# A change to a kernel

A Trainium2 kernel in raw Bass. Each change is traced through the code before it is run; then its result is given, and at the end why.

## The inputs

From the reference program:

~~~python
D_MODEL = 1024
BATCH = 1
SEQ = 256
DEPTH = 4
N_MIXERS = 3
N_A = (DEPTH + 2) // 3
N_B = (DEPTH + 1) // 3
N_C = DEPTH // 3
N_HEADS = 16
HEAD_DIM = D_MODEL // N_HEADS
D_FF = ((8 * D_MODEL // 3 + 127) // 128) * 128
ROPE_THETA = 500000.0
ROT_DIM = HEAD_DIM // 4
Q_BLOCK = 128
EPS = 1e-6
NEG = -1e30
MOBA_BLOCK = 256
MOBA_TOPK = 3
MOBA_Q_CHUNK = 32
MLA_Q_RANK = 384
MLA_KV_RANK = 256
MLA_NOPE = 64
MLA_ROPE = 32
MLA_V = 64
MLA_IN = MLA_Q_RANK + MLA_KV_RANK + MLA_ROPE
DEPTH_2 = 2
HEAD_DIM_2 = 64
DA_HEADS = 4
DA_QK = HEAD_DIM_2
DA_V = 2 * HEAD_DIM_2
DA_WIDTH = DA_HEADS * DA_V
ROT_DIM_2 = HEAD_DIM_2 // 4
SC_WIDTH = 256
SC_GROUPS = 4
CONV_W = 3
GLA_HEADS = 4
GLA_DK = 32
GLA_DV = 64
GLA_KW = GLA_HEADS * GLA_DK
GLA_VW = GLA_HEADS * GLA_DV
GLA_GATE_RANK = 16
GLA_GATE_TEMP = 16.0
GLA_CHUNK = 64
MIX_WIDTH = DA_WIDTH + SC_WIDTH + GLA_VW
IN_WIDTH = 3088
PEER_HEADS = 8
PEER_NKEYS = 128
PEER_EXPERTS = PEER_NKEYS * PEER_NKEYS
PEER_HALF = 128
PEER_TOPK = 16
def setup_inputs(seed=0):
    out = dict(first_inputs(seed))
    for name, value in second_inputs(seed + 1).items():
        if name != "x":
            out[name + "_2"] = value
    return out
def setup_inputs(seed=0):
    import zlib
    import numpy as np
    out = dict(_drawn_inputs(seed))
    spreads = {}
    factors = {'mla_q_norm': 8.0,
     'mla_kv_norm': 5.017,
     'diff_norm_2': 4.348,
     'gla_b_gate_2': 2.971,
     'gla_norm_2': 6.99,
     'norm_ffn_2': 7.541}
    for name, (base, spread) in spreads.items():
        noise = np.random.default_rng([zlib.crc32(name.encode()), seed]).standard_normal(out[name].shape)
        drawn = base * np.exp(spread * noise) if base else spread * noise
        out[name] = __import__('jax').numpy.asarray(drawn.astype(out[name].dtype))
    for name, factor in factors.items():
        out[name] = (out[name] * factor).astype(out[name].dtype)
    return out
~~~

## The kernel

This version passes the check below. Parts that the changes do not touch are left out, as marked.

~~~python
import math
from contextlib import ExitStack
import numpy as np
import concourse.bass as bass
from concourse import mybir
F32 = mybir.dt.float32
U32 = mybir.dt.uint32
I32 = mybir.dt.int32
F32R = mybir.dt.float32r
ALU = mybir.AluOpType
ACT = mybir.ActivationFunctionType
AX = mybir.AxisListType.X
P = 128
D = 1024
TOK = 256
TT = TOK // P
KT = D // P
HEADS = 16
# ... lines 19 to 22 left out
FFN_STEPS = D_FF // FFN_STEP
# ... lines 24 to 36 left out
PK_HEADS, NKEYS, TOPK = 8, 128, 16
EXPERTS = NKEYS * NKEYS
PICKS = PK_HEADS * TOPK
GSLOTS, GCOLS = 4, 512
DSLOTS, DROWS = 2, 256
ROWSLOTS = GSLOTS * KT * GCOLS // D
# ... lines 43 to 48 stand in the diff
class Phase:
    def __init__(self, kind, i=None, j=None, which=None, gain=None, last=None):
        self.kind, self.i, self.j, self.which, self.gain, self.last = kind, i, j, which, gain, last
# ... lines 52 to 66 left out
RAISES = {
# ... lines 68 to 72 left out
    "ffn": dict(wide=2 * FFN_STEPS, wide_read=2 * FFN_STEPS, silu=2 * FFN_STEPS,
                gated=2 * FFN_STEPS, hid_hi=2 * FFN_STEPS, deep=FFN_STEPS, half_deep=1, resid=4, wide_hi=2 * FFN_STEPS,
                wide_lo=2 * FFN_STEPS, deep_hi=FFN_STEPS, deep_lo=FFN_STEPS),
# ... lines 76 to 78 left out
    "moba": dict(wide_hi=12, wide_lo=12, wide=12, wide_read=12, deep=4, half_deep=1, resid=4, rotated=1, turned=8, moved_even=4,
                 moved_odd=4, scores=HEADS, masked=HEADS, row_max=HEADS, exps=HEADS,
                 probs=HEADS, probs_T=HEADS, weights=HEADS, mixed=HEADS, mixed_read=HEADS),
    "mla": dict(wide=18, wide_read=18, deep=4, half_deep=1, resid=4, rotated=3, mean_square=1, rstd=1,
                turned=20, moved_even=10, moved_odd=10,
# ... lines 84 to 94 stand in the diff
    for i in range(DEPTH):
        phases += [Phase("norm_split", gain=("norm_ffn1", i)), Phase("ffn", which=1, i=i),
# ... lines 97 to 105 left out
    for n, ph in enumerate(phases):
        ph.n = n
        ph.at = dict(total)
        for name, count in RAISES[ph.kind].items():
            total[name] = total.get(name, 0) + count
    return phases
def build(nc, A, out, stop=None):
    phases = plan()[:stop]
    ctx = ExitStack()
    with ctx:
        def sb(name, shape, dt=F32):
            return ctx.enter_context(nc.sbuf_tensor(name, shape, dt))
# ... lines 118 to 121 left out
        row_ring = wide_ring[:].rearrange("p a b c -> p (a b c)").rearrange("p (n d) -> p n d", d=D)
        resid = sb("resid", [P, TT, D])
        xn = sb("xn", [P, TT, D])
        xT = sb("xT", [P, KT, TOK])
# ... lines 126 to 135 left out
        def cut(at, *shape):
            n = int(np.prod(shape))
            assert at + n <= 18432, (at, shape)
            v = arena[:, at:at + n]
            names = " ".join("abcd"[:len(shape)])
            if len(shape) == 1:
                return v
            return v.rearrange(f"p ({names}) -> p {names}",
                               **{x: s for x, s in zip("abcd", shape)})
# ... lines 145 to 179 left out
        m2_tmp = cut(14592, 2, 512)
# ... lines 181 to 203 stand in the diff
        mask_T = sb("mask_T", [P, TRI])
# ... lines 205 to 208 left out
        iota16 = sb("iota16", [P, TOPK])
# ... lines 210 to 221 left out
        minus_lam = sb("minus_lam", [P, DEPTH2])
# ... lines 223 to 228 stand in the diff
        S = {name: sem(name) for name in (
# ... lines 230 to 261 left out
            "rotated",
# ... lines 263 to 274 stand in the diff
            "diag_in", "diag_exp", "diag_ready", "diag_mm",
# ... lines 276 to 284 left out
        wide_in = [sem(f"wide_in{i}") for i in range(GSLOTS)]
        deep_in = [sem(f"deep_in{i}") for i in range(DSLOTS)]
        gain_in = [sem(f"gain_in{i}") for i in range(2)]
        row_in = [sem(f"row_in{i}") for i in range(ROWSLOTS)]
        def seen(count):
            return max(count, 0)
        class Chain:
# ... lines 292 to 297 left out
            def enter(self, r, per):
                self.start, self.per, self.passed = self.n, per, r * per
            def leave(self, passes):
                assert self.n == self.start + self.per
                self.n, self.passed = self.start + passes * self.per, 0
        def half_panel(ph, panel, j):
            if ph.kind == "ffn":
                return panel.rearrange("p k (u j m) -> p k u j m", u=2, j=2)[:, :, :, j]
# ... lines 306 to 311 stand in the diff
            if ph.kind == "sb":
                return of("sb", A["sb_w_qkv"][ph.j], KT, xT)
# ... lines 314 to 337 left out
        pk_groups = [[pk_keys[:, m]] for m in range(2)]
        def turned_to(ph, g):
# ... lines 340 to 348 left out
                return MLA_QK, ml_T[0:MLA_QK, g - 4], 512
# ... lines 350 to 358 stand in the diff
                if n % 2 != (0 if name == "moved_even" else 1):
                    continue
                parts, dst, cols = turned_to(ph, g)
                eng.wait_ge(S["turned"], seen(n + 1))
                src = work[n % 4][0:parts, 0:cols]
                if len(dst.shape) == 3:
                    src = src.rearrange("p (a b) -> p a b", a=dst.shape[1])
                op(dst, src).then_inc(S[name], 1)
        wide_dmas, n = [], [0] * GSLOTS
        for ph in phases:
# ... lines 369 to 380 left out
        def _(sp):
# ... lines 382 to 396 left out
            for ph in phases:
                if ph.kind == "ffn":
# ... lines 399 to 417 left out
                    else:
                        for s in range(head, FFN_STEPS):
# ... lines 420 to 426 stand in the diff
                                     w.rearrange("(k p) n -> p k n", p=P)[:, :, c0:c0 + n])]
# ... lines 428 to 431 left out
            last = phases[-1]
            if last.kind == "norm_final":
                sp.wait_ge(S["normed"], last.at["normed"] + 2)
                src = xn
            else:
                sp.wait_ge(S["resid"], last.at.get("resid", 0) + RAISES[last.kind].get("resid", 0))
                src = resid
            sp.dma_start(out[0].rearrange("(t p) d -> p t d", p=P), src[:]).then_inc(S["stored"], 16)
            sp.wait_ge(S["stored"], 16)
        @block.tensor
        def _(pe):
# ... lines 443 to 451 left out
            def split_mm(o, w, x, start, stop):
                mm(o, w[0], x[0], start=start, stop=False, skip_group_check=True)
                mm(o, w[0], x[1], start=False, stop=False, skip_group_check=True)
                return mm(o, w[1], x[0], start=False, stop=stop, skip_group_check=True)
            def split_products(ph):
                for k, (_, _, _, _, _, layout) in enumerate(panels(ph)):
                    for j in range(2):
                        pe.wait_ge(S["wide_lo"], ph.at["wide_lo"] + 2 * k + j + 1)
                        t = ph.at["wide"] + 2 * k + j
                        pe.wait_ge(S["wide_read"], t - 3)
                        for i in range(2):
                            for c in range(KT):
                                if layout == "T":
                                    left = [w[:, j, c, i] for w in (wide_hi, wide_lo)]
                                    right = [x[:, c] for x in (x_hi, x_lo)]
                                else:
                                    left = [x[:, c, i * P:(i + 1) * P] for x in (x_hi, x_lo)]
                                    right = [w[:, j, c].rearrange("p u m -> p (u m)")
                                             for w in (wide_hi, wide_lo)]
                                ins = split_mm(work[t % 4][:, i * TOK:(i + 1) * TOK], left, right,
                                               c == 0, c == KT - 1)
                        ins.then_inc(S["wide"], 1)
# ... lines 474 to 517 left out
            def turn_groups(ph, first, groups):
                for g, tiles in enumerate(groups):
                    n = ph.at["turned"] + first + g
                    pe.wait_ge(S["moved_even" if n % 2 == 0 else "moved_odd"], seen((n - 4) // 2 + 1))
                    for i, src in enumerate(tiles):
                        ins = nc.tensor.transpose(work[n % 4][0:src.shape[1], i * P:(i + 1) * P],
                                                  src, ident[:])
                    ins.then_inc(S["turned"], 1)
# ... lines 526 to 672 left out
            def parallel_mixer(ph):
# ... lines 674 to 724 left out
                for u in range(2 * DA_HEADS + 3):
# ... lines 726 to 730 left out
                    if u >= 3 and u % 2 == 1:
# ... lines 732 to 737 left out
                        mm(o[:, P:256], w[:, P:TOK], v[:, 0], start=True, stop=False,
                           skip_group_check=True)
                        mm(o[:, P:256], w[:, TOK:TRI], v[:, 1], start=False, stop=True,
                           skip_group_check=True).then_inc(S["mixed"], 1)
                pe.wait_ge(S["rotated"], at["rotated"] + 2)
                turn_groups(ph, 4, m2_out_groups)
                pe.wait_ge(S["moved_even"], at["moved_even"] + 4)
                pe.wait_ge(S["moved_odd"], at["moved_odd"] + 4)
# ... lines 746 to 766 stand in the diff
                 "moba": block_attention, "mla": latent_attention, "mix2": parallel_mixer,
                 "peer": product_keys}[ph.kind](ph)
        @block.scalar
        def _(act):
            chain = Chain(act, "act_chain")
            A_ = nc.scalar.activation
            def move(dst, src):
# ... lines 774 to 780 left out
            act.dma_start(resid[:], A["x"][0].rearrange("(t p) d -> p t d", p=P)).then_inc(S["x_in"], 16)
# ... lines 782 to 784 left out
            for i in range(DEPTH2):
# ... lines 786 to 790 left out
                for c in range(2):
                    param(conv_taps[:, i, c], A["conv_w_2"][i].rearrange("j (c p) -> c p j", p=P)[c])
            param(gate_bias[:], A["gla_b_gate_2"].rearrange("l p -> p l"))
# ... lines 794 to 800 stand in the diff
                       accum_out=small[:, t:t + 1]).then_inc(S["square_sum"], 1)
                if ph.kind == "norm":
                    move_turned(act, ph, range(4), move, "moved_even")
                elif ph.kind == "norm_split":
# ... lines 805 to 807 left out
                    for g in range(4):
                        n = ph.at.get("turned", 0) + g
                        act.wait_ge(S["turned"], n + 1)
                        t, half = g // 2, g % 2
                        A_(x_hi[:, 4 * half:4 * half + 4, t * P:(t + 1) * P],
                           work[n % 4][:, :].rearrange("p (a b) -> p a b", a=4),
                           ACT.Copy).then_inc(S["x_hi"], 1)
                    if ph.n + 1 < len(phases):
                        wide_half(phases[ph.n + 1], 0, 1)
            def projections(ph):
                for s in range(1, len(panels(ph))):
                    wide_half(ph, s, 0)
                    wide_half(ph, s, 1)
# ... lines 821 to 826 left out
            def wide_half(ph, s, j, r=None):
                g = ph.at.get("wide", 0) // 2 + s
                need = 16 * wide_dmas[g]
                act.wait_ge(wide_in[g % GSLOTS], need if r is None else r * 32 + need)
                need = ph.at.get("wide", 0) + 2 * (s - 1) + j + 1
                if r is None:
                    act.wait_ge(S["wide"], seen(need))
                else:
                    act.wait_ge(S["wide"], r * 8 + need)
                A_(wide_hi[:, j], half_panel(ph, wide_ring[:, g % GSLOTS], j),
                   ACT.Copy).then_inc(S["wide_hi"], 1)
# ... lines 838 to 922 left out
            def take(ph, turn):
# ... lines 924 to 941 left out
                    dst = m2_v[:, j]
# ... lines 943 to 948 stand in the diff
                l = m2_la[:, 1]
                chain(A_(l, m2_la[:, 0], ACT.Abs))
                chain(A_(l, l, ACT.Exp, scale=-1.0))
                A_(l, l, ACT.Ln, bias=1.0).then_inc(S["decay_l"], 1)
                for t in range(TT):
# ... lines 954 to 956 left out
                    A_(d, d, ACT.Exp).then_inc(S["diag_exp"], 1)
                act.wait_ge(S["qs_in"], i + 1)
                A_(m2_la[:, 2], m2_la[:, 2], ACT.Exp).then_inc(S["qs_exp"], 1)
                take(ph, 6)
                take(ph, 7)
                for n in range(1, 2 * NSUB):
# ... lines 963 to 966 left out
                    A_(k, k, ACT.Exp, scale=-1.0).then_inc(S["ks_exp"], 1)
# ... lines 968 to 972 left out
                act.wait_ge(S["wide_read"], ph.at["wide_read"] + 6)
# ... lines 974 to 976 left out
                for u in range(2 * DA_HEADS + 1):
                    if u < 2 * DA_HEADS:
                        act.wait_ge(S["probs_T"], seen(ph.at.get("probs_T", 0) + u // 2))
# ... lines 980 to 1004 stand in the diff
                 "peer": product_keys}[ph.kind](ph)
        @block.vector
        def _(dve):
            V = nc.vector
            chain = Chain(dve, "dve_chain")
            def move(dst, src):
                return V.tensor_copy(dst, src)
            def wide_half(ph, s, j, r=None):
                need = ph.at.get("wide_hi", 0) + 2 * s + j + 1
                dve.wait_ge(S["wide_hi"], need if r is None else r * 8 + need)
                slot = (ph.at.get("wide", 0) // 2 + s) % GSLOTS
                V.tensor_tensor(wide_lo[:, j], half_panel(ph, wide_ring[:, slot], j),
                                wide_hi[:, j].bitcast(F32), ALU.subtract
                                ).then_inc(S["wide_lo"], 1)
            def split_projections(ph):
                wide_half(ph, 0, 1)
                n_panels = len(panels(ph))
                for k in range(n_panels):
                    for j in range(2):
# ... lines 1024 to 1032 stand in the diff
                            rows, c = ((sb_v, c - 16) if ph.kind == "sb" else
                                       (mo_qk, c) if k < 4 else (mo_v, c - 16))
                            dst, b = rows[:, :, c * P:(c + 2) * P], b.rearrange("p (t n) -> p t n", t=TT)
                        V.tensor_copy(dst, b).then_inc(S["wide_read"], 1)
# ... lines 1037 to 1058 left out
                        V.tensor_copy(dst, b[:, 0:n]).then_inc(S["wide_read"], 1)
# ... lines 1060 to 1314 left out
            def parallel_mixer(ph):
# ... lines 1316 to 1452 left out
                dve.wait_ge(S["mixed"], at.get("mixed", 0) + DA_HEADS)
# ... lines 1454 to 1460 left out
                V.tensor_scalar(small[:, 40:48], small[:, 32:40], 1.0 / DA_V, EPS, ALU.mult,
                                ALU.add).then_inc(S["mean_square"], 1)
# ... lines 1463 to 1467 left out
                V.tensor_tensor(o8, o8, diff_gain[:, i].unsqueeze(1).to_broadcast([P, 8, DA_V]),
# ... lines 1469 to 1583 stand in the diff
                 "peer": product_keys}[ph.kind](ph)
        @block.gpsimd
        def _(pool):
            G = nc.gpsimd
# ... lines 1588 to 1600 left out
            G.affine_select(out=ident[:], in_=ident[:], pattern=[[-1, P]], compare_op=ALU.not_equal,
                            fill=1.0, base=0, channel_multiplier=1).then_inc(S["identity"], 1)
# ... lines 1603 to 1627 left out
            def power(ph, k, dst, src):
# ... lines 1629 to 1667 stand in the diff
                        power(ph, t, small[:, 4 + t:5 + t], small[:, 2 + t:3 + t])
                    k = norms.index(ph)
# ... lines 1670 to 1700 left out
~~~

## The check

Each version is built for the chip and then run in the instruction-level simulator with its race detector on. The run must end, and the outputs must be finite and agree with the reference within bounds. A version can fail by a data race, a semaphore race, a deadlock, NaN or inf, wrong values, a read of memory that it has not written, or a refusal by the build. The simulator fills memory that was never written with NaN and refuses most reads of bytes that still belong to an earlier tile.

## Change 1, to the kernel above

~~~diff
--- before.py
+++ after.py
@@ -43,6 +43,25 @@
 SPLIT = ("ffn", "sb", "moba", "peer")
 NORMS = ("norm", "norm_split", "norm_final")
 BURST = 16
+STEPS = TT * PK_HEADS
+def on_tensor(step):
+    return range(1, BURST, 2) if step < STEPS - 2 else range(1, BURST, 4)
+GATHERS = [("u", 0)]
+for _step in range(1, STEPS):
+    GATHERS += [("u", _step), ("v", _step - 1)]
+GATHERS += [("v", STEPS - 1)]
+def count_rows():
+    used, mixed, after = 0, 0, {}
+    for table, step in GATHERS:
+        for n in range(BURST):
+            if table == "v" and n in on_tensor(step):
+                mixed += 1
+                after[table, step, n] = ("row_mixed", mixed)
+            else:
+                used += 1
+                after[table, step, n] = ("row_used", used)
+    return used, mixed, after
+ROWS_USED, ROWS_MIXED, ROW_AFTER = count_rows()
 FREQS = [16, ROPE, 16]
 FREQ_AT = [0, 8, 24]
 NFREQ = 32
@@ -84,11 +103,10 @@
                 scores=HEADS, masked=HEADS, row_max=HEADS, exps=HEADS,
                 probs=HEADS, probs_T=HEADS, weights=HEADS, mixed=HEADS, mixed_read=HEADS),
     "mix2": dict(wide=14, wide_read=14, deep=4, half_deep=1, resid=4, rotated=2, mean_square=2, rstd=2,
-                 turned=8, moved_even=4, moved_odd=4,
+                 turned=10, moved_even=5, moved_odd=5,
                  scores=8, masked=8, row_max=8, exps=8, probs=8, probs_T=4, weights=4,
                  mixed=4, mixed_read=4),
-    "peer": dict(wide_hi=8, wide_lo=8, wide=8, wide_read=8, turned=2, moved_even=1, moved_odd=1, key_scores=8,
-                 key_scores_read=8, row_used=4 * PICKS),
+    "peer": dict(wide_hi=8, wide_lo=8, wide=8, wide_read=8, resid=4),
 }
 def plan():
     phases = []
@@ -181,23 +199,11 @@
         m2_mixT = xT
         m2_qsb = xn[:, 0, :].rearrange("p (n h i) -> p n h i", h=GLA_HEADS, i=SUB)
         m2_ks = xn[:, 1, :].rearrange("p (n t) -> p n t", t=TOK)
-        pk_qT = cut(0, 16, TOK)
-        pk_keys, pk_keysT = cut(4096, 2, P), cut(4352, 2, P)
-        pk_v, pk_i = cut(4608, 16, TOPK), cut(4864, 16, TOPK).bitcast(U32)
-        pk_if = cut(5120, 16, TOPK)
-        pk_sc, pk_ci = cut(5376, PK_HEADS, TOPK), cut(5504, PK_HEADS, TOPK).bitcast(U32)
-        pk_den, pk_dots = cut(5632, PK_HEADS), cut(5664, 2, BURST)
-        pk_S = cut(6144, TT, 16, NKEYS)
-        pk_hot = cut(10240, PK_HEADS * TOPK, TOPK)
-        pk_ab, pk_abu = cut(12288, 2, PICKS), cut(12544, 2, PICKS).bitcast(U32)
-        pk_e, pk_gate = cut(12800, 2, PICKS), cut(13056, TT, PICKS)
-        pk_dot, pk_coef = cut(13312, PICKS), cut(13440, PICKS)
-        pk_idx = cut(13568, TT, PICKS).bitcast(U32)
-        pk_burst = cut(13824, 2, BURST).bitcast(U32)
-        head_S, head_v = cut(13856, 2, NKEYS), cut(14112, 2, TOPK)
-        head_i = cut(14144, 2, TOPK).bitcast(U32)
-        head_sc, head_ci = cut(14176, TOPK), cut(14192, TOPK).bitcast(U32)
-        pk_cands = cut(14336, PK_HEADS, TOPK * TOPK)
+        pk_S = cut(0, PK_HEADS, TT, 2, NKEYS)
+        pk_q = cut(4096, 2, 2, TOK)
+        pk_cands = cut(5120, TOPK * TOPK)
+        pk_hot = cut(5376, 2 * TOPK, TOPK)
+        pk_diag = xT[:].rearrange("p c t -> p (c t)").rearrange("p (b n m) -> p b n m", b=2, n=BURST // 2)
         ident = sb("ident", [P, P])
         ones = sb("ones", [P, P])
         later = sb("later", [P, P])
@@ -223,6 +229,24 @@
         conv_taps = sb("conv_taps", [P, DEPTH2, 2, 3])
         gate2 = sb("gate2", [GLA_RANK, DEPTH2, P])
         gate_bias = sb("gate_bias", [P, DEPTH2])
+        pk_keys = sb("pk_keys", [P, 2, P])
+        pk_keysT = sb("pk_keysT", [P, 2, P])
+        pk_v = sb("pk_v", [P, 2, TOPK])
+        pk_i = sb("pk_i", [P, 2, TOPK], U32)
+        pk_if = sb("pk_if", [P, 2, TOPK])
+        pk_sc = sb("pk_sc", [P, 2, TOPK])
+        pk_ci = sb("pk_ci", [P, TOPK], U32)
+        pk_abu = sb("pk_abu", [P, 2, TOPK], U32)
+        pk_ab = sb("pk_ab", [P, 2, TOPK])
+        pk_e = sb("pk_e", [P, 2, TOPK])
+        pk_idx = sb("pk_idx", [P, STEPS, TOPK], U32)
+        pk_neg = sb("pk_neg", [P, 2])
+        pk_gate = sb("pk_gate", [P, 4, TOPK])
+        pk_den = sb("pk_den", [P, 4])
+        pk_rden = sb("pk_rden", [P, 1])
+        pk_dot = sb("pk_dot", [P, 2, BURST])
+        pk_gelu = sb("pk_gelu", [P, 2, BURST])
+        pk_coef = sb("pk_coef", [P, 2, BURST])
         bank = [ctx.enter_context(nc.psum_tensor(f"bank{i}", [P, 512], F32)) for i in range(8)]
         acc = [[bank[0], bank[1]], [bank[2], bank[3]]]
         work = bank[4:8]
@@ -263,12 +287,15 @@
             "key_scores",
             "key_scores_read",
             "row_used",
+            "row_mixed",
+            "pick_stage",
+            "scored",
             "picked",
-            "dots_moved",
-            "row_asked",
-            "numbers",
+            "gate_exp",
             "gelu",
-            "gate_exp_in", "gate_exp",
+            "rden",
+            "coef",
+            "diag_made",
             "decay_x", "decay_l",
             "gate_mm",
             "running",
@@ -306,6 +333,9 @@
             return panel.rearrange("p k (j u m) -> p k j u m", u=2, j=2)[:, :, j]
         def ds(at, n):
             return bass.ds(at, n)
+        def row_at(ph, n):
+            slot = (ph.at["wide"] // 2 + n // 4) % GSLOTS
+            return row_ring[:, 4 * slot + n % 4]
         def panels(ph):
             def of(kind, w, kt, src):
                 return [(w, kt, src, c0, n, lay) for c0, n, lay in panels_of(kind)]
@@ -350,9 +380,11 @@
             if ph.kind == "mix2":
                 if g < 4:
                     return P, m2_qkT[:, 2 * g:2 * g + 2].rearrange("p c t -> p (c t)"), 512
+                if g >= 8:
+                    return P, pk_keysT[:, g - 8], P
                 c, n = ((0, 2), (2, 2), (6, 1), (7, 1))[g - 4]
                 return P, m2_mixT[:, c:c + n].rearrange("p c t -> p (c t)"), n * TOK
-            return P, pk_keysT[:, g], P
+            raise ValueError(ph.kind)
         def move_turned(eng, ph, groups, op, name):
             for g in groups:
                 n = ph.at.get("turned", 0) + g
@@ -420,7 +452,8 @@
                             step(s, s)
                 elif ph.kind in ("sb", "moba", "mla", "mix2", "peer"):
                     if ph.kind == "mix2" and ph.i > 0:
-                        sp.wait_ge(S["row_used"], ph.at["row_used"])
+                        sp.wait_ge(S["row_used"], ROWS_USED * ph.i)
+                        sp.wait_ge(S["row_mixed"], ROWS_MIXED * ph.i)
                     for k, (w, kt, _, c0, n, _) in enumerate(panels(ph)):
                         def cols(slot, w=w, kt=kt, c0=c0, n=n):
                             return [(wide_ring[:, slot, 0:kt, 0:n],
@@ -746,21 +779,46 @@
                 pe.wait_ge(S["conv_done"], i + 1)
                 for k in range(4):
                     out_product(ph, k, m2_mixT)
+                pe.wait_ge(S["keys_in"], 32 * (i + 1))
+                turn_groups(ph, 8, pk_groups)
             def product_keys(ph):
-                split_products(ph)
-                pe.wait_ge(S["keys_in"], 32 * (ph.i + 1))
-                pe.wait_ge(S["wide_read"], ph.at["wide_read"] + 8)
-                turn_groups(ph, 0, pk_groups)
-                pe.wait_ge(S["moved_even"], ph.at["moved_even"] + 1)
-                pe.wait_ge(S["moved_odd"], ph.at["moved_odd"] + 1)
-                for n in range(8):
-                    t, g = n // 4, n % 4
-                    pe.wait_ge(S["key_scores_read"], seen(8 * ph.i + n - 3 if n > 3 else 0))
-                    for i in range(4):
-                        c = 4 * g + i
-                        ins = mm(work[n % 4][:, i * P:(i + 1) * P], pk_qT[:, c, t * P:(t + 1) * P],
-                                 pk_keysT[:, c % 2], start=True, stop=True, skip_group_check=True)
+                at, i = ph.at, ph.i
+                mixer = phases[ph.n - 2].at
+                pe.wait_ge(S["moved_even"], mixer["moved_even"] + 5)
+                pe.wait_ge(S["moved_odd"], mixer["moved_odd"] + 5)
+                for h in range(PK_HEADS):
+                    j = h % 2
+                    pe.wait_ge(S["wide_lo"], at["wide_lo"] + h + 1)
+                    pe.wait_ge(S["wide_read"], at["wide_read"] + max(h - 1, 0))
+                    for m in range(2):
+                        for c in range(KT):
+                            ins = split_mm(work[j][:, m * TOK:(m + 1) * TOK],
+                                           [w[:, j, c, m] for w in (wide_hi, wide_lo)],
+                                           [x[:, c] for x in (x_hi, x_lo)], c == 0, c == KT - 1)
+                    ins.then_inc(S["wide"], 1)
+                    pe.wait_ge(S["wide_read"], at["wide_read"] + h + 1)
+                    pe.wait_ge(S["key_scores_read"], seen(PK_HEADS * i + h - 1 if h > 1 else PK_HEADS * i))
+                    for t in range(TT):
+                        for m in range(2):
+                            o = work[2 + j][:, (2 * t + m) * P:(2 * t + m + 1) * P]
+                            ins = mm(o, pk_q[:, j, m, t * P:(t + 1) * P], pk_keysT[:, m], start=True,
+                                     stop=True, skip_group_check=True)
                     ins.then_inc(S["key_scores"], 1)
+                made = 0
+                for s in range(STEPS):
+                    t = s // PK_HEADS
+                    burst = GATHERS.index(("v", s))
+                    for k, n in enumerate(on_tensor(s)):
+                        made += 1
+                        pe.wait_ge(S["diag_made"], ROWS_MIXED * i + made)
+                        pe.wait_ge(row_in[n], 16 * (len(GATHERS) * i + burst + 1))
+                        first = s % PK_HEADS == 0 and k == 0
+                        last = s % PK_HEADS == PK_HEADS - 1 and k == len(on_tensor(s)) - 1
+                        for h in range(2):
+                            ins = mm(acc[t][h][:, :], pk_diag[:, s % 2, k],
+                                     row_at(ph, n)[:, h * 512:(h + 1) * 512], start=first, stop=last,
+                                     skip_group_check=True)
+                        ins.then_inc(S["row_mixed"], 1)
             pe.wait_ge(S["identity"], 1)
             for ph in phases:
                 {"norm": norm, "norm_split": norm, "norm_final": lambda ph: None, "ffn": ffn, "sb": stick_breaking,
@@ -794,7 +852,6 @@
             def norm(ph):
                 act.wait_ge(S["x_in"], 16)
                 act.wait_ge(S["normed"], ph.at.get("normed", 0))
-                act.wait_ge(S["row_used"], ph.at.get("row_used", 0))
                 for t in range(TT):
                     act.wait_ge(S["resid"], seen(ph.at.get("resid", 0) - 2 * (TT - 1 - t)))
                     A_(xn[:, t], resid[:, t], ACT.Square,
@@ -943,6 +1000,8 @@
                 A_(dst, b[:, 0:n], ACT.Copy).then_inc(S["wide_read"], 1)
             def parallel_mixer(ph):
                 i = ph.i
+                act.dma_start(pk_keys[:, 0], A["peer_keys1_2"][i]).then_inc(S["keys_in"], 16)
+                act.dma_start(pk_keys[:, 1], A["peer_keys2_2"][i]).then_inc(S["keys_in"], 16)
                 for turn in range(4):
                     take(ph, turn)
                 act.wait_ge(S["decay_x"], i + 1)
@@ -980,25 +1039,35 @@
                         soft_exp(ph, u)
                     if u >= 2 and u % 2 == 0:
                         move_probs(ph, u // 2 - 1)
-                move_turned(act, ph, range(4, 8), move, "moved_even")
+                move_turned(act, ph, range(4, 10), move, "moved_even")
             def product_keys(ph):
-                act.wait_ge(S["normed"], ph.at["normed"])
-                act.dma_start(pk_keys[:, 0], A["peer_keys1_2"][ph.i]).then_inc(S["keys_in"], 16)
-                act.dma_start(pk_keys[:, 1], A["peer_keys2_2"][ph.i]).then_inc(S["keys_in"], 16)
-                projections(ph)
-                move_turned(act, ph, range(2), move, "moved_even")
-                for n in range(8):
-                    act.wait_ge(S["key_scores"], seen(8 * ph.i + n + 1))
-                    t, g = n // 4, n % 4
-                    A_(pk_S[:, t, 4 * g:4 * g + 4].rearrange("p c n -> p (c n)"), work[n % 4][:, :],
+                i, at = ph.i, ph.at
+                for h in range(PK_HEADS):
+                    if h + 2 < PK_HEADS:
+                        wide_half(ph, (h + 2) // 2, h % 2)
+                    act.wait_ge(S["key_scores"], PK_HEADS * i + h + 1)
+                    A_(pk_S[:, h].rearrange("p t m n -> p (t m n)"), work[2 + h % 2][:, :],
                        ACT.Copy).then_inc(S["key_scores_read"], 1)
-                for t in range(TT):
-                    act.wait_ge(S["gate_exp_in"], seen(2 * ph.i + t + 1))
-                    g = pk_gate[:, t]
-                    A_(g, g, ACT.Exp).then_inc(S["gate_exp"], 1)
-                    act.wait_ge(S["dots_moved"], seen(16 * (2 * ph.i + t) + 8))
-                    act.wait_ge(S["row_used"], ph.at.get("row_used", 0) + 256 * t)
-                    A_(pk_coef, pk_dot, ACT.Gelu).then_inc(S["gelu"], 1)
+                def gates(s):
+                    act.wait_ge(S["scored"], STEPS * i + s + 1)
+                    act.wait_ge(S["coef"], STEPS * i + max(s - 3, 0))
+                    A_(pk_gate[:, s % 4], pk_sc[:, s % 2], ACT.Exp, bias=pk_neg[:, s % 2:s % 2 + 1],
+                       accum_out=pk_den[:, s % 4:s % 4 + 1]).then_inc(S["gate_exp"], 1)
+                gates(0)
+                gates(1)
+                made = 0
+                for s in range(STEPS):
+                    if s + 2 < STEPS:
+                        gates(s + 2)
+                    act.wait_ge(S["row_used"], ROWS_USED * i + ROW_AFTER["u", s, BURST - 1][1])
+                    A_(pk_gelu[:, s % 2], pk_dot[:, s % 2], ACT.Gelu).then_inc(S["gelu"], 1)
+                    act.wait_ge(S["coef"], STEPS * i + s + 1)
+                    if s >= 2:
+                        act.wait_ge(S["row_mixed"],
+                                    ROWS_MIXED * i + ROW_AFTER["v", s - 2, on_tensor(s - 2)[-1]][1])
+                    for k, n in enumerate(on_tensor(s)):
+                        A_(pk_diag[:, s % 2, k], ident[:], ACT.Copy,
+                           scale=pk_coef[:, s % 2, n:n + 1]).then_inc(S["diag_made"], 1)
             for ph in phases:
                 {"norm": norm, "norm_split": norm, "norm_final": norm, "ffn": ffn, "sb": stick_breaking,
                  "moba": block_attention, "mla": latent_attention, "mix2": parallel_mixer,
@@ -1024,9 +1093,7 @@
                         t = ph.at["wide"] + 2 * k + j
                         dve.wait_ge(S["wide"], t + 1)
                         b, c = work[t % 4][:, :], 4 * k + 2 * j
-                        if ph.kind == "peer":
-                            dst = pk_qT[:, c:c + 2].rearrange("p c t -> p (c t)")
-                        elif ph.kind == "sb" and k < 4:
+                        if ph.kind == "sb" and k < 4:
                             dst = (sb_qT if k < 2 else sb_kT)[:, c % 8:c % 8 + 2]
                             dst = dst.rearrange("p c t -> p (c t)")
                         else:
@@ -1469,115 +1536,151 @@
                                 ALU.mult).then_inc(S["rotated"], 1)
                 move_turned(dve, ph, range(4, 8), move, "moved_odd")
                 add_deep(ph, 4, 1.0)
-            def top16(lists, carry):
-                def carried():
-                    if carry:
-                        dve.sem_inc(S["carried"])
-                carried()
-                for vals, _, src in lists:
-                    ins = V.max(vals[:, 0:8], src)
-                chain(ins)
-                carried()
-                for vals, idx, src in lists:
-                    V.max_index(idx[:, 0:8], vals[:, 0:8], src)
-                for vals, _, src in lists:
-                    ins = V.match_replace(src, vals[:, 0:8], src, -3e38)
-                chain(ins)
-                carried()
-                for vals, _, src in lists:
-                    ins = V.max(vals[:, 8:16], src)
-                chain(ins)
-                carried()
-                for vals, idx, src in lists:
-                    ins = V.max_index(idx[:, 8:16], vals[:, 8:16], src)
-                chain(ins)
-            def pairs(dst, v1, v2):
-                return V.tensor_tensor(dst.rearrange("p (a b) -> p a b", a=TOPK),
-                                       v1.unsqueeze(2).to_broadcast([P, TOPK, TOPK]),
-                                       v2.unsqueeze(1).to_broadcast([P, TOPK, TOPK]), ALU.add)
-            def pick_heads(t):
-                top16([(pk_v[:, c], pk_i[:, c], pk_S[:, t, c]) for c in range(2 * PK_HEADS)], False)
-                V.tensor_copy(pk_if, pk_i)
-                for h in range(PK_HEADS):
-                    ins = pairs(pk_cands[:, h], pk_v[:, 2 * h], pk_v[:, 2 * h + 1])
-                chain(ins)
-                top16([(pk_sc[:, h], pk_ci[:, h], pk_cands[:, h]) for h in range(PK_HEADS)], False)
-            HEAD_WAITS = 11
-            def pick_head(t, h):
-                chain(V.tensor_copy(head_S, pk_S[:, t, ds(2 * h, 2)]))
-                top16([(head_v[:, m], head_i[:, m], head_S[:, m]) for m in range(2)], True)
-                chain(pairs(pk_cands[:, 0], head_v[:, 0], head_v[:, 1]))
-                top16([(head_sc, head_ci, pk_cands[:, 0])], True)
-                V.tensor_copy(pk_if[:, ds(2 * h, 2)], head_i)
-                V.tensor_copy(pk_ci[:, ds(h, 1)].rearrange("p a b -> p (a b)"), head_ci)
-                chain(V.tensor_copy(pk_sc[:, ds(h, 1)].rearrange("p a b -> p (a b)"), head_sc))
-            def pick(ph, t):
-                g = pk_gate[:, t].rearrange("p (h s) -> p h s", s=TOPK)
-                V.tensor_tensor(g, pk_sc, pk_sc[:, :, 0:1].to_broadcast([P, PK_HEADS, TOPK]),
-                                ALU.subtract).then_inc(S["gate_exp_in"], 1)
-                ci = pk_ci.rearrange("p h s -> p (h s)")
-                V.tensor_scalar(pk_abu[:, 0], ci, 4, None, ALU.logical_shift_right)
-                chain(V.tensor_scalar(pk_abu[:, 1], ci, 15, None, ALU.bitwise_and))
-                chain(V.tensor_copy(pk_ab.rearrange("p a b -> p (a b)"),
-                                    pk_abu.rearrange("p a b -> p (a b)")))
-                shape = [P, PICKS, TOPK]
-                for m in range(2):
-                    chain(V.tensor_tensor(pk_hot, pk_ab[:, m].unsqueeze(2).to_broadcast(shape),
-                                          iota16[:].unsqueeze(1).to_broadcast(shape), ALU.is_equal))
-                    hot = pk_hot.rearrange("p (h s) j -> p h s j", h=PK_HEADS)
-                    which = pk_if.rearrange("p (h m) j -> p h m j", m=2)[:, :, m].unsqueeze(
-                        2).to_broadcast([P, PK_HEADS, TOPK, TOPK])
-                    chain(V.tensor_tensor(hot, hot, which, ALU.mult))
-                    chain(V.tensor_reduce(pk_e[:, m], pk_hot, AX, ALU.add))
-                chain(V.tensor_scalar(pk_e[:, 0], pk_e[:, 0], float(NKEYS), float(ph.i * EXPERTS),
-                                      ALU.mult, ALU.add))
-                V.tensor_tensor(pk_idx[:, t], pk_e[:, 0], pk_e[:, 1], ALU.add).then_inc(S["picked"], 1)
-                dve.wait_ge(S["gate_exp"], seen(2 * ph.i + t + 1))
-                chain(V.tensor_reduce(pk_den, g, AX, ALU.add))
-                chain(V.reciprocal(pk_den, pk_den))
-                chain(V.tensor_tensor(g, g, pk_den.unsqueeze(2).to_broadcast([P, PK_HEADS, TOPK]),
-                                      ALU.mult))
+                move_turned(dve, ph, range(8, 10), move, "moved_odd")
+            PICK_STAGES = 15
+            def pick_stage(ph, s, n):
+                i, t, h, b = ph.i, s // PK_HEADS, s % PK_HEADS, s % 2
+                S2 = [pk_S[:, h, t, m] for m in range(2)]
+                cands = pk_cands
+                if n == 0:
+                    dve.wait_ge(S["key_scores_read"], PK_HEADS * i + h + 1)
+                else:
+                    dve.wait_ge(S["pick_stage"], PICK_STAGES * (STEPS * i + s) + n)
+                if n == 0:
+                    for m in range(2):
+                        ins = V.max(pk_v[:, m, 0:8], S2[m])
+                elif n == 1:
+                    for m in range(2):
+                        V.max_index(pk_i[:, m, 0:8], pk_v[:, m, 0:8], S2[m])
+                    for m in range(2):
+                        ins = V.match_replace(S2[m], pk_v[:, m, 0:8], S2[m], -3e38)
+                elif n == 2:
+                    for m in range(2):
+                        ins = V.max(pk_v[:, m, 8:16], S2[m])
+                elif n == 3:
+                    for m in range(2):
+                        ins = V.max_index(pk_i[:, m, 8:16], pk_v[:, m, 8:16], S2[m])
+                elif n == 4:
+                    V.tensor_copy(pk_if[:, 0], pk_i[:, 0])
+                    V.tensor_scalar(pk_if[:, 1], pk_i[:, 1], float(i * EXPERTS), None, ALU.add)
+                    ins = V.tensor_tensor(cands.rearrange("p (a b) -> p a b", a=TOPK),
+                                          pk_v[:, 0].unsqueeze(2).to_broadcast([P, TOPK, TOPK]),
+                                          pk_v[:, 1].unsqueeze(1).to_broadcast([P, TOPK, TOPK]), ALU.add)
+                elif n == 5:
+                    dve.wait_ge(S["gate_exp"], STEPS * i + max(s - 1, 0))
+                    ins = V.max(pk_sc[:, b, 0:8], cands)
+                elif n == 6:
+                    V.tensor_scalar(pk_neg[:, b:b + 1], pk_sc[:, b, 0:1], -1.0, None, ALU.mult)
+                    V.max_index(pk_ci[:, 0:8], pk_sc[:, b, 0:8], cands)
+                    ins = V.match_replace(cands, pk_sc[:, b, 0:8], cands, -3e38)
+                elif n == 7:
+                    ins = V.max(pk_sc[:, b, 8:16], cands)
+                elif n == 8:
+                    dve.sem_inc(S["scored"], 1)
+                    ins = V.max_index(pk_ci[:, 8:16], pk_sc[:, b, 8:16], cands)
+                elif n == 9:
+                    V.tensor_scalar(pk_abu[:, 0], pk_ci[:], 4, None, ALU.logical_shift_right)
+                    ins = V.tensor_scalar(pk_abu[:, 1], pk_ci[:], 15, None, ALU.bitwise_and)
+                elif n == 10:
+                    ins = V.tensor_copy(pk_ab[:], pk_abu[:])
+                elif n == 11:
+                    shape = [P, 2 * TOPK, TOPK]
+                    ins = V.tensor_tensor(pk_hot, pk_ab[:].rearrange("p m s -> p (m s)").unsqueeze(
+                        2).to_broadcast(shape), iota16[:].unsqueeze(1).to_broadcast(shape), ALU.is_equal)
+                elif n == 12:
+                    hot = pk_hot.rearrange("p (m s) j -> p m s j", m=2)
+                    ins = V.tensor_tensor(hot, hot, pk_if[:].unsqueeze(2).to_broadcast(
+                        [P, 2, TOPK, TOPK]), ALU.mult)
+                elif n == 13:
+                    ins = V.tensor_reduce(pk_e[:].rearrange("p m s -> p (m s)"), pk_hot, AX, ALU.add)
+                else:
+                    ins = V.scalar_tensor_tensor(out=pk_idx[:, s], in0=pk_e[:, 0], scalar=float(NKEYS),
+                                                 in1=pk_e[:, 1], op0=ALU.mult, op1=ALU.add)
+                ins.then_inc(S["pick_stage"], 1)
             def product_keys(ph):
-                split_projections(ph)
-                move_turned(dve, ph, range(2), move, "moved_odd")
-                dve.wait_ge(S["key_scores_read"], 8 * ph.i + 4)
-                pick_heads(0)
-                pick(ph, 0)
-                dve.wait_ge(S["key_scores_read"], 8 * ph.i + 8)
-                used = ph.at.get("row_used", 0)
-                for t in range(TT):
-                    with dve.Fori(0, PICKS // BURST) as r:
-                        if t == 0:
-                            chain.enter(r, HEAD_WAITS)
-                            pick_head(1, r)
-                            chain.leave(PK_HEADS)
-                        for n in range(BURST):
-                            base = used + 256 * t
-                            dve.wait_ge(row_in[n], r * 16 + (16 * (base // BURST) + 16))
-                            V.tensor_tensor_reduce(out=row_ring[:, n], in0=row_ring[:, n],
-                                                   in1=xn[:, t], scale=1.0, scalar=0.0, op0=ALU.mult,
-                                                   op1=ALU.add, accum_out=pk_dots[:, 0, n:n + 1]
-                                                   ).then_inc(S["row_used"], 1)
-                        dve.wait_ge(S["row_used"], r * BURST + (used + 256 * t + BURST))
-                        V.tensor_copy(pk_dot[:, ds(r * BURST, BURST)], pk_dots[:, 0]
-                                      ).then_inc(S["dots_moved"], 1)
-                        dve.wait_ge(S["dots_moved"], r + (16 * (2 * ph.i + t) + 1))
-                    if t == 0:
-                        pick(ph, 1)
-                    dve.wait_ge(S["gelu"], seen(2 * ph.i + t + 1))
-                    chain(V.tensor_tensor(pk_coef, pk_coef, pk_gate[:, t], ALU.mult))
-                    with dve.Fori(0, PICKS // BURST) as r:
-                        V.tensor_copy(pk_dots[:, 1], pk_coef[:, ds(r * BURST, BURST)]
-                                      ).then_inc(S["dots_moved"], 1)
-                        dve.wait_ge(S["dots_moved"], r + (16 * (2 * ph.i + t) + 9))
-                        for n in range(BURST):
-                            base = used + 256 * t + PICKS
-                            dve.wait_ge(row_in[n], r * 16 + (16 * (base // BURST) + 16))
-                            V.scalar_tensor_tensor(out=resid[:, t], in0=row_ring[:, n],
-                                                   scalar=pk_dots[:, 1, n:n + 1], in1=resid[:, t],
-                                                   op0=ALU.mult, op1=ALU.add
-                                                   ).then_inc(S["row_used"], 1)
-                            dve.wait_ge(S["row_used"], r * BURST + (base + n + 1))
+                i, at = ph.i, ph.at
+                def copy_q(h):
+                    dve.wait_ge(S["wide"], at["wide"] + h + 1)
+                    dve.wait_ge(S["key_scores"], PK_HEADS * i + max(h - 1, 0))
+                    V.tensor_copy(pk_q[:, h % 2].rearrange("p m t -> p (m t)"), work[h % 2][:, :]
+                                  ).then_inc(S["wide_read"], 1)
+                def split_head(h):
+                    wide_half(ph, h // 2, h % 2)
+                def pick(s):
+                    for n in range(PICK_STAGES):
+                        pick_stage(ph, s, n)
+                def dot(s, n):
+                    burst = GATHERS.index(("u", s))
+                    dve.wait_ge(row_in[n], 16 * (len(GATHERS) * i + burst + 1))
+                    V.tensor_tensor_reduce(out=row_at(ph, n), in0=row_at(ph, n), in1=xn[:, s // PK_HEADS],
+                                           scale=1.0, scalar=0.0, op0=ALU.mult, op1=ALU.add,
+                                           accum_out=pk_dot[:, s % 2, n:n + 1]).then_inc(S["row_used"], 1)
+                def reciprocal(s):
+                    dve.wait_ge(S["gate_exp"], STEPS * i + s + 1)
+                    V.reciprocal(pk_rden[:], pk_den[:, s % 4:s % 4 + 1]).then_inc(S["rden"], 1)
+                def coefficients(s):
+                    dve.wait_ge(S["rden"], STEPS * i + s + 1)
+                    dve.wait_ge(S["gelu"], STEPS * i + s + 1)
+                    if s >= 2:
+                        dve.wait_ge(S["diag_made"],
+                                    ROWS_MIXED * i + ROW_AFTER["v", s - 2, on_tensor(s - 2)[-1]][1])
+                    V.scalar_tensor_tensor(out=pk_coef[:, s % 2], in0=pk_gelu[:, s % 2], scalar=pk_rden[:, 0:1],
+                                           in1=pk_gate[:, s % 4], op0=ALU.mult, op1=ALU.mult
+                                           ).then_inc(S["coef"], 1)
+                def accumulate(s):
+                    t, burst = s // PK_HEADS, GATHERS.index(("v", s))
+                    dve.wait_ge(S["coef"], STEPS * i + s + 1)
+                    for n in range(BURST):
+                        if n in on_tensor(s):
+                            continue
+                        dve.wait_ge(row_in[n], 16 * (len(GATHERS) * i + burst + 1))
+                        dve.wait_ge(S["row_used"], ROWS_USED * i + ROW_AFTER["v", s, n][1] - 1)
+                        V.scalar_tensor_tensor(out=resid[:, t], in0=row_at(ph, n),
+                                               scalar=pk_coef[:, s % 2, n:n + 1], in1=resid[:, t],
+                                               op0=ALU.mult, op1=ALU.add).then_inc(S["row_used"], 1)
+                def add_mixed(t):
+                    s = PK_HEADS * t + PK_HEADS - 1
+                    dve.wait_ge(S["row_used"], ROWS_USED * i + ROW_AFTER["v", s, BURST - 1 - (BURST - 1 in on_tensor(s))][1])
+                    dve.wait_ge(S["row_mixed"], ROWS_MIXED * i + ROW_AFTER["v", s, on_tensor(s)[-1]][1])
+                    for h in range(2):
+                        r = resid[:, t, h * 512:(h + 1) * 512]
+                        V.tensor_tensor(r, acc[t][h][:, :], r, ALU.add).then_inc(S["resid"], 1)
+                split_head(1)
+                copy_q(0)
+                split_head(2)
+                pick(0)
+                dve.sem_inc(S["picked"], 1)
+                copy_q(1)
+                split_head(3)
+                pick(1)
+                dve.sem_inc(S["picked"], 1)
+                copy_q(2)
+                split_head(4)
+                for s in range(STEPS):
+                    for n in range(BURST):
+                        if s == 0 and n in (2, 4, 6):
+                            copy_q(n // 2 + 2)
+                            split_head(n // 2 + 4)
+                        if s == 0 and n in (8, 10):
+                            copy_q(n // 2 + 2)
+                        dot(s, n)
+                        if s + 2 < STEPS and n < PICK_STAGES:
+                            pick_stage(ph, s + 2, n)
+                        if s > 0 and n == 3:
+                            reciprocal(s - 1)
+                        if s > 0 and n == 5:
+                            coefficients(s - 1)
+                    if s + 2 < STEPS:
+                        dve.wait_ge(S["pick_stage"], PICK_STAGES * (STEPS * i + s + 3))
+                        dve.sem_inc(S["picked"], 1)
+                    if s > 0:
+                        accumulate(s - 1)
+                    if s == PK_HEADS:
+                        add_mixed(0)
+                reciprocal(STEPS - 1)
+                coefficients(STEPS - 1)
+                accumulate(STEPS - 1)
+                add_mixed(1)
             for ph in phases:
                 {"norm": norm, "norm_split": norm, "norm_final": norm, "ffn": ffn, "sb": stick_breaking,
                  "moba": block_attention, "mla": latent_attention, "mix2": parallel_mixer,
@@ -1629,39 +1732,23 @@
                 pool.wait_ge(S["mean_square"], ph.at.get("mean_square", 0) + k + 1)
                 G.tensor_tensor(dst, src, minus_half[:, 0:src.shape[1]], ALU.pow).then_inc(S["rstd"], 1)
             def gather(ph):
-                used = ph.at.get("row_used", 0)
-                tables = [A["peer_u_2"].rearrange("l e d -> (l e) d"),
-                          A["peer_v_2"].rearrange("l e d -> (l e) d")]
-                pool.wait_ge(S["wide"], ph.at["wide"] + 8)
-                for t in range(TT):
-                    pool.wait_ge(S["picked"], seen(2 * ph.i + t + 1))
-                    for m in range(2):
-                        base = used + 256 * t + PICKS * m
-                        def burst(r, parity, first):
-                            c = r * (2 * BURST) + parity * BURST
-                            G.tensor_copy(pk_burst[:, parity], pk_idx[:, t, ds(c, BURST)]
-                                          ).then_inc(S["numbers"], 1)
-                            k = (base // BURST) + parity + 1
-                            pool.wait_ge(S["numbers"], r * 2 + k)
-                            for n in range(BURST):
-                                if not first:
-                                    pool.wait_ge(S["row_used"],
-                                                 r * 2 * BURST + (base + parity * BURST + n - BURST + 1))
-                                    pool.sem_inc(S["row_asked"])
-                                G.indirect_dma_start(
-                                    row_ring[:, n], None, tables[m],
-                                    bass.IndirectOffsetOnAxis(ap=pk_burst[:, parity, n:n + 1], axis=0)
-                                ).then_inc(row_in[n], 16)
-                        if base == 0:
-                            burst(0, 0, True)
-                            burst(0, 1, False)
-                            with pool.Fori(1, PICKS // BURST // 2) as r:
-                                for parity in range(2):
-                                    burst(r, parity, False)
+                i = ph.i
+                tables = {"u": A["peer_u_2"].rearrange("l e d -> (l e) d"),
+                          "v": A["peer_v_2"].rearrange("l e d -> (l e) d")}
+                for b, (table, s) in enumerate(GATHERS):
+                    if table == "u":
+                        pool.wait_ge(S["picked"], STEPS * i + s + 1)
+                    for n in range(BURST):
+                        if b == 0:
+                            pool.wait_ge(S["wide_lo"], ph.at["wide_lo"] + 2 * (n // 4 + 1))
                         else:
-                            with pool.Fori(0, PICKS // BURST // 2) as r:
-                                for parity in range(2):
-                                    burst(r, parity, False)
+                            name, count = ROW_AFTER[(*GATHERS[b - 1], n)]
+                            per = ROWS_USED if name == "row_used" else ROWS_MIXED
+                            pool.wait_ge(S[name], per * i + count)
+                        G.indirect_dma_start(
+                            row_at(ph, n), None, tables[table],
+                            bass.IndirectOffsetOnAxis(ap=pk_idx[:, s, n:n + 1], axis=0)
+                        ).then_inc(row_in[n], 16)
             for ph in phases:
                 if ph.kind in NORMS:
                     for t in range(TT):
~~~

### Trace

1. The diff in order.
 - Constants: STEPS = 16, `on_tensor`, GATHERS (32 bursts), ROW_AFTER counts.
 - RAISES: mix2 turned/moved become 10/5/5; peer keeps the wide counts and gains resid=4.
 - Arena: pk_S, pk_q, pk_cands, pk_hot; pk_diag lies on xT. The small pk_* buffers become separate SBUF tensors.
 - Semaphores: row_mixed, pick_stage, scored, rden, coef, diag_made come in; dots_moved, numbers, row_asked, gate_exp_in go.
 - `row_at`; `turned_to` for the keys; SP waits before mix2 with i > 0.
 - PE: key transposes move into mix2; a per-head query/score loop; diagonal matmuls into `acc`.
 - ACT: key loads, score copies, gates, gelu, diagonals.
 - DVE: 15 pick stages per step, interleaved with dots, accumulations and `add_mixed`.
 - Pool: unrolled gathers straight from pk_idx.

2. Row counts. Bursts run u0, u1, v0, u2, v1, ..., u15, v14, v15. DVE runs dot(0), dot(1), accumulate(0), dot(2), accumulate(1), ..., accumulate(15), the same order. `on_tensor` takes 8 rows for steps 0 to 13 and 4 for steps 14 and 15, so ROWS_MIXED = 120 and ROWS_USED = 512 - 120 = 392. A refill of row n waits for ROW_AFTER of the preceding burst, whichever engine used the row. Each row_in[n] gets 32 DMAs per peer phase, and each refill waits for consumption of the last, so `16 * (len(GATHERS) * i + burst + 1)` counts correctly. This closes.

3. Could the first gathers overwrite panels still needed? Row n lies in panel n//4 by `row_at`, and burst 0 waits for `wide_lo + 2 * (n // 4 + 1)`, both halves of that panel. DVE subtracts only after ACT has made wide_hi, so both readers of that panel are finished. Closed by that wait.

4. Is pk_idx ready when `picked` rises? Stage 14 writes pk_idx[:, s] and increments pick_stage on completion. The loop waits for `PICK_STAGES * (STEPS * i + s + 3)` before `dve.sem_inc(S["picked"], 1)`. The two startup calls do not: `pick(0)` is followed at once by `dve.sem_inc(S["picked"], 1)`. The Trainium skill's PSUM page says that a sequencer-only increment can fire when prior instructions are dispatched but not complete. Pool's burst 0 for rows 0 to 3 needs only picked = 1 and wide_lo + 2, given by split_head(1) before the pick. No other wait on that path covers stage 14. This is a possible data race on pk_idx, if the bare increment is modelled as the page says. It stays open, and startup is followed next.

5. Startup, head 0, i = 0, counts relative to the phase. ACT's norm made wide_hi half 1 of panel 0; half 0's maker is left out, but the new PE loop begins with `wide_lo + 1` as the old one did. PE head 0 raises wide to 1. DVE does split_head(1) and copy_q(0), so wide_read = 1. PE then scores head 0; ACT has made head 2's high half on wide = 1 and copies the scores, so key_scores_read = 1. split_head(2) and pick(0) can proceed. Stage 5 of step 0 waits for gate_exp >= 0, already true.

6. Heads 1 and 2. copy_q(1) makes wide_read = 2, PE scores head 1, ACT gives key_scores_read = 2 and wide_hi for head 3. split_head(3) and pick(1) pass; stage 5 of step 1 also waits for 0, since `max(s - 1, 0)` = 0. copy_q(2) makes wide_read = 3, and split_head(4) gets its high half from ACT's h = 2 trip. No block so far.

7. The DVE loop at s = 0.
 - n = 0 and 1: dots, then stages 0 and 1 of step 2; key_scores_read = 3 is reachable because wide_read = 3.
 - n = 2: copy_q(3) (`n // 2 + 2` = 3) and split_head(5), then dot and stage 2.
 - n = 3: dot and stage 3.
 - n = 4: copy_q(4), wide_read = 5, and split_head(6), whose high half comes from ACT's h = 4 trip; then dot and stage 4.
 - n = 5: dot(0, 5), whose gather needs wide_lo 4, present; then stage 5 of step 2.
 
 That stage waits `dve.wait_ge(S["gate_exp"], STEPS * i + max(s - 1, 0))` with s = 2, so gate_exp >= 1. copy_q(5) comes only at n = 6, copy_q(6) at n = 8 and copy_q(7) at n = 10.

8. Can ACT raise gate_exp before then? The only increment is in `gates(s)`. `gates(0)` stands after the whole `for h in range(PK_HEADS)` loop on ACT, and every trip waits `S["key_scores"], PK_HEADS * i + h + 1`. At h = 5 ACT makes head 7's high half on wide = 6, which PE gives: wide_lo 6 came from split_head(5), and wide_read 4 is met. ACT then waits for key_scores = 6.

9. Can PE give key_scores = 6? At h = 5 PE has done the query matmuls, then waits `wide_read + h + 1` = 6. copy_q has run for heads 0 to 4, so wide_read = 5. The sixth increment is copy_q(5), behind DVE's gate_exp wait. The cycle is DVE at step 2 stage 5 -> ACT gates(0) -> key_scores 6 -> PE -> wide_read 6 -> DVE copy_q(5). The old peer code waited for gate_exp at 2 * i + t + 1 from the start of its count, so no earlier phase supplies a spare 1. These lines are all printed, and the ordering is fixed on each engine. The deadlock holds on every schedule.

10. Remaining places, briefly.
 - pk_q slots: copy_q(h) waits for scores of h - 2; closes.
 - pk_sc, two slots: stage 5 of step s wants gate s - 2 finished. That is the right hazard count, and it is exactly the wait that starts too early.
 - pk_diag over xT: ACT begins after heads end and uses s % 2, guarded by row_mixed of s - 2; the peer operands are x_hi and x_lo, not xT. Closes for the printed readers.
 - ACT's reads of pk_coef are guarded by diag_made of s - 2; DVE's own accumulate(s - 2) stands ahead of reciprocal(s), whose `rden` coefficients(s) waits for.
 - `acc`: first on each t's first matmul starts a bank, last on its final one, and add_mixed waits for row_mixed. Closes.
 - New operands: PSUM is read by one input only in add_mixed, and Pool touches no PSUM.

11. Weighing. Step 4 is a hazard whose detection depends on how the bare sem_inc is modelled. Steps 7 to 9 are a closed three-engine wait cycle in the first peer phase, independent of timing. The forecast is a deadlock, with DVE held on gate_exp >= 1, ACT on key_scores 6 and PE on wide_read 6; a data race on pk_idx is the second candidate.

Verdict before the run: it deadlocks (chance of passing: 3 in 100).

### Result

The version failed with a data race.

~~~text
RaceCondition: Single-core race (core 0)
READ(pk_idx) without proper synchronization with prior op WRITE(pk_idx) which is DVE instruction #1728, but this READ is only synchronized with DVE instructions through #1727.
Prior Instruction I-21182 : DVE TensorScalarPtr wait:S[pick_stage]>=14 out=[dt.uint32@pk_idx_set:[[256, 128], [1, 16]]] in=[dt.float32@pk_e_set:[[32, 128], [1, 16]], 128, dt.float32@pk_e_set+16:[[32, 128], [1, 16]]] op0=AluOpType.mult reverse0=False op1=AluOpType.add reverse1=False apply_transpose=False is_tensor_scalar_addr=False is_scalar_tensor_tensor=True is_tensor_tensor_scan=False negate_second_output=False  update:S[pick_stage]++1
Current Instruction I-25213 :  PL DMACopy out=[dt.float32@wide_ring_set+8192:[[16384, 128], [1, 1024]]] in=[dt.float32@in_peer_u_2_set:[[1024, 32768], [1, 1024]], dt.uint32@pk_idx_set:[[256, 128], [1, 1]], R[Pool_last_index_25211]] queue=qPoolDynamic mode=Copy oob_is_err=True cce_op=AluOpType.bypass single_packet=False ant_dge_precooked=False  update:S[row_in0]+=16
~~~

## Trying a fix

Step 4 found it: stage 14 is DVE #1728, waiting on pick_stage>=14, and burst 0's read for row_in0 is ordered only through #1727. `pick` must wait for completed stages before `picked` rises. Steps 7 to 9 hold too: move startup `gates` into ACT's head loop.

~~~diff
--- before.py
+++ after.py
@@ -1043,4 +1043,9 @@
             def product_keys(ph):
                 i, at = ph.i, ph.at
+                def gates(s):
+                    act.wait_ge(S["scored"], STEPS * i + s + 1)
+                    act.wait_ge(S["coef"], STEPS * i + max(s - 3, 0))
+                    A_(pk_gate[:, s % 4], pk_sc[:, s % 2], ACT.Exp, bias=pk_neg[:, s % 2:s % 2 + 1],
+                       accum_out=pk_den[:, s % 4:s % 4 + 1]).then_inc(S["gate_exp"], 1)
                 for h in range(PK_HEADS):
                     if h + 2 < PK_HEADS:
@@ -1049,11 +1054,6 @@
                     A_(pk_S[:, h].rearrange("p t m n -> p (t m n)"), work[2 + h % 2][:, :],
                        ACT.Copy).then_inc(S["key_scores_read"], 1)
-                def gates(s):
-                    act.wait_ge(S["scored"], STEPS * i + s + 1)
-                    act.wait_ge(S["coef"], STEPS * i + max(s - 3, 0))
-                    A_(pk_gate[:, s % 4], pk_sc[:, s % 2], ACT.Exp, bias=pk_neg[:, s % 2:s % 2 + 1],
-                       accum_out=pk_den[:, s % 4:s % 4 + 1]).then_inc(S["gate_exp"], 1)
-                gates(0)
-                gates(1)
+                    if h < 2:
+                        gates(h)
                 made = 0
                 for s in range(STEPS):
@@ -1610,4 +1610,5 @@
                     for n in range(PICK_STAGES):
                         pick_stage(ph, s, n)
+                    dve.wait_ge(S["pick_stage"], PICK_STAGES * (STEPS * i + s + 1))
                 def dot(s, n):
                     burst = GATHERS.index(("u", s))
~~~

Both startup picks now finish stage 14 before the bare increment. `gates(0)` needs only scores of head 0, and `gates(1)` only those of head 1, both copied by ACT just before; DVE then finds gate_exp 1 at step 2 stage 5 and reaches `copy_q(5)`. No count changes. The later waits recount without a cycle. The remaining risk is another hazard hidden by the early failure, perhaps against left-out lines. Chance of passing: 77 in 100.

The patched version passed the check.

The pass confirms that the patched version has no reported race and no deadlock; it was not run on a chip. It cures the race at its source. "`pick` must wait" is too strong: Pool could wait on `pick_stage` itself. The patch orders more at startup: `copy_q(1)`, already behind stage 14 in DVE's queue, now also waits for its completion, and ACT's head 1 waits for `scored`, raised at the start of stage 8 of pick 0. The `gates` hunk was not tested alone, so the run does not prove its need.

## Why change 1 failed

The deciding rule is in the Trainium skill's PSUM page: a sequencer-only increment can fire when earlier instructions are dispatched but unfinished, while one attached to an engine instruction fires on completion. Before the change, `picked` was attached to the instruction that wrote `pk_idx[:, t]`, so it protected Pool's read. A chip would be exposed too: stale indices could fetch wrong rows (not run).

The trace in hindsight. Step 11 went wrong. Step 4 had found the reported race, with the right lines and the right page, but step 11 called it a hazard "whose detection depends on how the bare sem_inc is modelled" and put the deadlock first.

The order was printed. DVE reaches step 2's stage 5 only after `dot(0, 0)` to `dot(0, 5)`. `dot(0, 0)` waits on `row_in[0]`, which the racing gather raises. The unordered read must therefore come before the blocked wait on every schedule.

The cycle of steps 7 to 9 follows from the failing code, but no run shows it, because the race stopped the first run. The patched version does not have it: `if h < 2:` followed by `gates(h)` lets ACT raise `gate_exp` while heads remain, before DVE needs it at step 2.

To carry over. When a bare `sem_inc` publishes a buffer that an engine instruction has just written, check for a wait that proves that instruction complete, or a drain of its engine, before the increment, or for such a wait on the reader's side before the read. When two faults are found, order them by data dependence: here the deadlocked wait could only be reached through the racing gather.
